# A change to a kernel

A Trainium2 kernel in Tile for eight cores. Each change is traced through the code before it is run; then its result is given, and at the end why.

## The inputs

From the reference program:

~~~python
D_MODEL = 2048
BATCH = 1
SEQ = 256
DEPTH = 1
EPS = 1e-6
CONV_A_WIDTH = D_MODEL
CONV_A_K = 3
SSM_EXPAND = 2
SSM_D_INNER = SSM_EXPAND * D_MODEL
SSM_HEAD_DIM = 64
SSM_HEADS = SSM_D_INNER // SSM_HEAD_DIM
SSM_GROUPS = 8
SSM_STATE = 128
SSM_CONV_K = 4
SSM_CONV_DIM = SSM_D_INNER + 2 * SSM_GROUPS * SSM_STATE
SSM_CHUNK = 128
SSM_NORM_GROUP = SSM_D_INNER // SSM_GROUPS
D_FF = -(-(8 * D_MODEL) // (3 * 256)) * 256
OFF_GATE_A = 0
OFF_GATE_B = D_MODEL
OFF_A = 2 * D_MODEL
OFF_Z = OFF_A + 3 * CONV_A_WIDTH
OFF_XBC = OFF_Z + SSM_D_INNER
OFF_DT = OFF_XBC + SSM_CONV_DIM
IN_COLS = OFF_DT + SSM_HEADS
kernel_name = "hybrid_shortconv_ssd_gated_block"
_drawn_inputs = setup_float32
def setup_float32(seed: int = 0) -> dict:
    key = jax.random.key(0)
    ks = jax.random.split(key, 20)
    L, D = DEPTH, D_MODEL
    f32 = jnp.float32
    def nrm(k, shape, fan_in):
        return jax.random.normal(k, shape, f32) * (fan_in ** -0.5)
    def gain(k, shape):
        return 1.0 + 0.02 * jax.random.normal(k, shape, f32)
    dt0 = jnp.exp(jax.random.uniform(ks[7], (L, SSM_HEADS), f32) * (np.log(0.1) - np.log(0.001)) + np.log(0.001))
    dt_bias = dt0 + jnp.log(-jnp.expm1(-dt0))
    a_log = jnp.log(jax.random.uniform(ks[8], (L, SSM_HEADS), f32, 1.0, 16.0))
    return {
        "x": jax.random.normal(ks[0], (BATCH, SEQ, D), f32),
        "norm_mix_g": gain(ks[1], (L, D)),
        "w_in": nrm(ks[2], (L, D, IN_COLS), D),
        "conv_a_w": nrm(ks[3], (L, CONV_A_K, CONV_A_WIDTH), CONV_A_K),
        "w_out_a": nrm(ks[4], (L, CONV_A_WIDTH, D), CONV_A_WIDTH),
        "ssm_conv_w": nrm(ks[5], (L, SSM_CONV_K, SSM_CONV_DIM), SSM_CONV_K),
        "ssm_conv_b": 0.02 * jax.random.normal(ks[6], (L, SSM_CONV_DIM), f32),
        "dt_bias": dt_bias,
        "a_log": a_log,
        "d_skip": gain(ks[9], (L, SSM_HEADS)),
        "ssm_norm_g": gain(ks[10], (L, SSM_D_INNER)),
        "w_out_ssm": nrm(ks[11], (L, SSM_D_INNER, D), SSM_D_INNER),
        "w_o": nrm(ks[12], (L, D, D), D),
        "norm_ffn_g": gain(ks[13], (L, D)),
        "w_ffn_gate": nrm(ks[14], (L, D, D_FF), D),
        "w_ffn_up": nrm(ks[15], (L, D, D_FF), D),
        "w_ffn_down": nrm(ks[16], (L, D_FF, D), D_FF),
        "norm_final_g": gain(ks[17], (D,)),
    }
def setup_float32(seed=0):
    import zlib
    import numpy as np
    out = dict(_drawn_inputs(seed))
    spreads = {}
    factors = {'ssm_conv_b': 4.327,
     'd_skip': 7.763,
     'ssm_norm_g': 5.948,
     'norm_ffn_g': 4.508,
     'norm_final_g': 2.825}
    for name, (base, spread) in spreads.items():
        noise = np.random.default_rng([zlib.crc32(name.encode()), seed]).standard_normal(out[name].shape)
        drawn = base * np.exp(spread * noise) if base else spread * noise
        out[name] = __import__('jax').numpy.asarray(drawn.astype(out[name].dtype))
    for name, factor in factors.items():
        out[name] = (out[name] * factor).astype(out[name].dtype)
    return out
def setup_inputs():
    return {k: jnp.asarray(v).astype(jnp.bfloat16) for k, v in setup_float32(0).items()}
~~~

## The kernel

This version passes the check below.

~~~python
import concourse.bass as bass
from concourse import mybir
BF = mybir.dt.bfloat16
F32 = mybir.dt.float32
ALU = mybir.AluOpType
AF = mybir.ActivationFunctionType
AX = mybir.AxisListType
EPS = 1e-6
CORES = [list(range(8))]
def input_shard_spec():
    a = ("core_a", "core_b", "hbm")
    last = (None, a)
    col = (None, None, a)
    return {
        "w_out_a": col, "w_out_ssm": col, "w_o": col,
        "w_ffn_gate": col, "w_ffn_up": col, "w_ffn_down": col,
        "conv_a_w": col, "ssm_norm_g": last, "d_skip": last, "dt_bias": last,
        "a_log": last, "norm_ffn_g": last, "norm_final_g": (a,),
    }
def bc(ap, axis, n):
    ap = ap.unsqueeze(axis)
    shape = list(ap.shape)
    shape[axis] = n
    return ap.broadcast_to(shape)
def kernel(tc, ins, outs):
    nc = tc.nc
    out = outs[0][0]
    x_d = ins["x"][0]
    w_in = ins["w_in"][0].rearrange("(j p) c -> p j c", p=128)
    V, S, P, T, SY = nc.vector, nc.scalar, nc.gpsimd, nc.tensor, nc.sync
    OFF_CB, OFF_A = 2048, 4096
    OFF_Z, OFF_XBC, OFF_DT = 10240, 14336, 20480
    from contextlib import ExitStack
    with ExitStack() as st:
        cpool = st.enter_context(tc.tile_pool(name="const", bufs=1))
        wpool = st.enter_context(tc.tile_pool(name="w", bufs=10))
        act = st.enter_context(tc.tile_pool(name="act", bufs=1))
        tmp = st.enter_context(tc.tile_pool(name="tmp", bufs=2))
        acc = st.enter_context(tc.tile_pool(name="acc", bufs=4, space=bass.MemoryType.PSUM))
        segp = st.enter_context(tc.tile_pool(name="segp", bufs=1, space=bass.MemoryType.PSUM))
        sm = st.enter_context(tc.tile_pool(name="sm", bufs=2, space=bass.MemoryType.PSUM))
        def ct(shape, dt, name):
            return cpool.tile(shape, dt, name=name)
        def at(shape, dt, name):
            return act.tile(shape, dt, name=name)
        def tt(shape, dt, name, bufs=None):
            n = mybir.dt.size(dt)
            for d in shape[1:]:
                n *= d
            tag = "t1k" if n <= 1032 else "t2k" if n <= 2048 else "t4k"
            return tmp.tile(shape, dt, name=name, tag=tag, bufs={"t1k": 8, "t2k": 3, "t4k": 1}[tag])
        def wt(name):
            return wpool.tile([128, 16, 256], BF, name=name, tag="w")
        def bank(shape, dt, name):
            return acc.tile(shape, dt, name=name, tag="acc")
        def small(shape, dt, name):
            return sm.tile(shape, dt, name=name, tag="sm")
        RB = at([128, 12288], BF, "RB")
        MRF = at([128, 4128], BF, "MRF")
        HGX = at([128, 6144], BF, "HGX")
        YA = RB[:, 0:4096].rearrange("p (r i f) -> p r i f", r=8, i=2)
        YB = [RB[:, 4096 * c + 4096:4096 * c + 8192].rearrange("p (r i f) -> p r i f", r=8, i=4) for c in range(2)]
        AR = [RB[:, 5120 * c:5120 * c + 5120] for c in range(2)]
        ARA = [a[:, 0:2048].rearrange("p (r j f) -> p r j f", r=8, j=2) for a in AR]
        ARB = [a[:, 2048:5120].rearrange("p (r j f) -> p r j f", r=8, j=3) for a in AR]
        ARH = [RB[0:64, 10240 + 1024 * c:11264 + 1024 * c].rearrange("p (r f) -> p r f", r=8) for c in range(2)]
        MR = [MRF[:, 2048 * c:2048 * c + 2048].rearrange("p (r i f) -> p r i f", r=8, i=2) for c in range(2)]
        FO = [MRF[:, 2064 * c:2064 * c + 2064].rearrange("p (r f) -> p r f", r=8) for c in range(2)]
        HG = [HGX[:, 3072 * c:3072 * c + 3072].rearrange("p (r i f) -> p r i f", r=8, i=3) for c in range(2)]
        x_sb = HGX[:, 0:4096].rearrange("p (t d) -> p t d", t=2)
        xr = x_d.rearrange("(t p) d -> p t d", p=128)
        for q in range(4):
            S.dma_start(out=x_sb[:, :, 512 * q:512 * q + 512], in_=xr[:, :, 512 * q:512 * q + 512])
        S.preload_act_table_set("natural_log_exp_and_others")
        stg = ct([58, 128], BF, "stg")
        SY.dma_start(out=stg[0:16, :], in_=ins["norm_mix_g"][0].rearrange("(r c) -> r c", c=128))
        pid = SY.partition_id()
        ident = ct([128, 128], BF, "ident")
        identf = ct([128, 128], F32, "identf")
        tri = ct([128, 128], BF, "tri")
        slow = ct([128, 128], BF, "slow")
        ones = ct([128, 128], BF, "ones")
        onesf = ct([128, 128], F32, "onesf")
        nhalf = ct([128, 2], F32, "nhalf")
        hp = ct([128, 3, 8], BF, "hp")
        with tc.manual_schedule(engines={mybir.EngineType.Pool, mybir.EngineType.DVE}):
            V.memset(ones[:], 1.0)
            V.memset(onesf[:], 1.0)
            V.memset(nhalf[:], -0.5)
            P.affine_select(out=ident[:], in_=ones[:], compare_op=ALU.is_equal, fill=0.0, base=0, pattern=[[-1, 128]], channel_multiplier=1)
            for n, k in enumerate(["dt_bias", "a_log"]):
                P.dma_start(out=hp[:, n, :], in_=ins[k][:].broadcast_to([128, 8]))
            gpid = P.partition_id()
            cw = ins["ssm_conv_w"][0]
            cbv = ins["ssm_conv_b"][0].rearrange("(o c) -> o c", o=1)
            for k in range(4):
                P.dma_start(out=stg[22 + 4 * k:26 + 4 * k, :], in_=cw[k:k + 1, bass.ds(gpid * 512, 512)].rearrange("k (i c) -> (k i) c", c=128))
            P.dma_start(out=stg[46:50, :], in_=cbv[:, bass.ds(gpid * 512, 512)].rearrange("k (i c) -> (k i) c", c=128))
            for n in range(2):
                P.dma_start(out=stg[38 + 4 * n:42 + 4 * n, :], in_=cw[:, bass.ds(gpid * 128 + 4096 + 1024 * n, 128)])
            P.dma_start(out=stg[50:52, :], in_=cbv.rearrange("o (n c) -> (o n) c", c=1024)[4:6, bass.ds(gpid * 128, 128)])
            P.dma_start(out=stg[16:22, :], in_=ins["conv_a_w"][0].rearrange("k (i c) -> (k i) c", c=128))
            P.affine_select(out=identf[:], in_=onesf[:], compare_op=ALU.is_equal, fill=0.0, base=0, pattern=[[-1, 128]], channel_multiplier=1)
            P.affine_select(out=tri[:], in_=ones[:], compare_op=ALU.is_ge, fill=0.0, base=0, pattern=[[1, 128]], channel_multiplier=-1)
            P.affine_select(out=slow[:], in_=ones[:], compare_op=ALU.is_gt, fill=0.0, base=0, pattern=[[-1, 128]], channel_multiplier=1)
            P.dma_start(out=stg[52:56, :], in_=ins["ssm_norm_g"][0].rearrange("(r c) -> r c", c=128))
            P.dma_start(out=hp[:, 2, :], in_=ins["d_skip"][:].broadcast_to([128, 8]))
            P.dma_start(out=stg[56:58, :], in_=ins["norm_ffn_g"][0].rearrange("(r c) -> r c", c=128))
        loads = []
        def ld(out, in_):
            r = SY.dma_start(out=out, in_=in_)
            loads.append(r)
            if len(loads) > 14:
                tc.add_manual_dep(r.ins, loads[-4].ins.name, mybir.DependencyInfo(mybir.DependencyClass.Sync, mybir.DependencyReason.DATA), reason="pace")
        wdt = ct([128, 16, 8], BF, "wdt")
        ld(out=wdt[:], in_=w_in[:, :, bass.ds(pid * 8 + OFF_DT, 8)])
        wxs = [wt("wxs0"), wt("wxs1")]
        wz = [wt("wz0"), wt("wz1")]
        wbc = wt("wbc")
        for q in range(4):
            ks = slice(4 * q, 4 * q + 4)
            for i in range(2):
                ld(out=wxs[i][:, ks, :], in_=w_in[:, ks, bass.ds(pid * 512 + OFF_XBC + 256 * i, 256)])
        def load_in(t, off, width=256, c0=0):
            for q in range(2):
                ks = slice(8 * q, 8 * q + 8)
                ld(out=t[:, ks, c0:c0 + width], in_=w_in[:, ks, bass.ds(off, width)])
        def load_st(t, src, c0, width):
            for q in range(2):
                ks = slice(8 * q, 8 * q + 8)
                ld(out=t[:, ks, 0:width], in_=src[:, ks, c0:c0 + width])
        load_in(wz[0], pid * 512 + OFF_Z)
        load_in(wbc, pid * 128 + OFF_XBC + 4096, 128, 0)
        load_in(wbc, pid * 128 + OFF_XBC + 5120, 128, 128)
        load_in(wz[1], pid * 512 + OFF_Z + 256)
        wc, wh, wb = wt("wc"), wt("wh"), wt("wb")
        load_in(wc, pid * 256 + OFF_A + 2048)
        load_in(wh, pid * 256 + OFF_A + 4096)
        load_in(wb, pid * 256 + OFF_A)
        wga, wgb = wt("wga"), wt("wgb")
        load_in(wga, pid * 256)
        load_in(wgb, pid * 256 + OFF_CB)
        xo = ct([128, 2, 256], BF, "xo")
        ld(out=xo[:], in_=xr[:, :, bass.ds(pid * 256, 256)])
        gfin = ct([128, 256], BF, "gfin")
        ld(out=gfin[:], in_=ins["norm_final_g"][:].rearrange("(o c) -> o c", o=1).broadcast_to([128, 256]))
        wos, woa, wwo = [wt("wos0"), wt("wos1")], wt("woa"), wt("wwo")
        osr = ins["w_out_ssm"][0].rearrange("(j p) c -> p j c", p=128)
        for i in range(2):
            load_st(wos[i], osr[:, 16 * i:16 * i + 16, :], 0, 256)
        load_st(woa, ins["w_out_a"][0].rearrange("(j p) c -> p j c", p=128), 0, 256)
        load_st(wwo, ins["w_o"][0].rearrange("(j p) c -> p j c", p=128), 0, 256)
        wg, wu = [], []
        gr = ins["w_ffn_gate"][0].rearrange("(j p) c -> p j c", p=128)
        ur = ins["w_ffn_up"][0].rearrange("(j p) c -> p j c", p=128)
        for i, (c0, wd) in enumerate([(448, 256), (0, 256), (256, 256)]):
            wg.append(wt(f"wg{i}"))
            load_st(wg[-1], gr, c0, wd)
            wu.append(wt(f"wu{i}"))
            load_st(wu[-1], ur, c0, wd)
        ORD = (4, 0, 1, 2, 3)
        wdn = []
        dr = ins["w_ffn_down"][0].rearrange("(r k) c -> r k c", k=704)
        for n, j in enumerate(ORD):
            if n % 2 == 0:
                wdn.append(wt(f"wdn{n}"))
            ld(out=wdn[n // 2][:, 8 * (n % 2):8 * (n % 2) + 8, :],
                         in_=dr[:, 128 * j:128 * j + 128, :].rearrange("r p c -> p r c"))
            if n == 1:
                wd5 = ct([128, 4, 256], BF, "wd5")
                d5 = ins["w_ffn_down"][0].rearrange("(q h k) c -> h k q c", h=2, k=704)
                for h in range(2):
                    ld(out=wd5[64 * h:64 * h + 64, :, :], in_=d5[h, 640:704, :, :])
        st.enter_context(tc.manual_schedule(engines={mybir.EngineType.PE, mybir.EngineType.DVE, mybir.EngineType.Activation, mybir.EngineType.Pool}))
        gm = ct([128, 16], F32, "gm")
        pg = small([128, 16], BF, "pg")
        T.transpose(pg[:], stg[0:16, :], ident[0:16, 0:16])
        V.tensor_copy(gm[:], pg[:])
        xT = at([128, 16, 256], BF, "xT")
        ssx = ct([128, 2, 4], F32, "ssx")
        pdt = small([128, 2, 8], F32, "pdt")
        for q in range(4):
            px = bank([128, 4, 256], BF, "px")
            for k in range(4):
                for t in range(2):
                    T.transpose(px[:, k, 128 * t:128 * t + 128], x_sb[:, t, 512 * q + 128 * k:512 * q + 128 * k + 128], ident[:])
            for k in range(0, 4, 2):
                j = 4 * q + k
                V.tensor_tensor(xT[:, j:j + 2, :], px[:, k:k + 2, :], bc(gm[:, j:j + 2], 2, 256), ALU.mult)
        for q in range(4):
            for t in range(2):
                junk = tt([128, 512], BF, "junk")
                S.activation(junk[:], x_sb[:, t, 512 * q:512 * q + 512], AF.Square, accum_out=ssx[:, t, q:q + 1])
        ctx1 = tc.collective(replica_groups=CORES, shared_outs=[RB[:], MRF[:], HGX[:]], sems=7)
        cc = ctx1.__enter__()
        nsem = [0]
        def send(dst, src, pat):
            s = cc.sems[nsem[0]]
            nsem[0] += 1
            inc = cc.remote_dma_broadcast_einops(dst, src, remote_sem=s, repeat=pat)
            cc.wait_inc(s, inc, acquire=[dst])
        for j in range(16):
            for t in range(2):
                T.matmul(pdt[:, t, :], xT[:, j, 128 * t:128 * t + 128], wdt[:, j, :], start=(j == 0 and t == 0), stop=(j == 15 and t == 1), skip_group_check=True)
        dgs = {}
        def rdiag(v, n):
            P.tensor_tensor(v[:], v[:], nhalf[:, 0:n], ALU.pow)
            dg = tt([128, n, 128], F32, "dg")
            for t in range(n):
                V.tensor_scalar(dg[:, t, :], identf[:], v[:, t:t + 1], None, ALU.mult)
            dgs[v.name] = dg
        def rows(v, n):
            pr = small([128, n * 128], F32, "prow")
            T.matmul(pr[:], onesf[:], dgs[v.name][:].rearrange("p a b -> p (a b)"), start=True, stop=True)
            return pr
        ssum = ct([128, 2], F32, "ssum")
        rc = ct([128, 2], F32, "rc")
        V.tensor_reduce(ssum[:], ssx[:], AX.X, ALU.add)
        V.tensor_scalar(rc[:], ssum[:], 1.0 / 2048, EPS, ALU.mult, ALU.add)
        rdiag(rc, 2)
        rb = ct([128, 256], F32, "rb")
        rb2 = ct([128, 256], F32, "rb2")
        dv = ct([128, 2, 8], F32, "dv")
        for t in range(2):
            V.scalar_tensor_tensor(dv[:, t, :], pdt[:, t, :], rc[:, t:t + 1], hp[:, 0, :], ALU.mult, ALU.add)
        dn = ct([128, 2, 8], F32, "dn")
        V.scalar_tensor_tensor(dn[:], dv[:], -1.0, dv[:], ALU.mult, ALU.min)
        ea = ct([128, 8], F32, "ea")
        S.activation(ea[:], hp[:, 1, :], AF.Exp)
        de = ct([128, 2, 8], F32, "de")
        S.activation(de[:], dn[:], AF.Exp)
        dl = ct([128, 2, 8], F32, "dl")
        S.activation(dl[:], de[:], AF.Ln, bias=1.0)
        dt = ct([128, 2, 8], F32, "dt")
        V.scalar_tensor_tensor(dt[:], dv[:], 0.0, dl[:], ALU.max, ALU.add)
        la = ct([128, 2, 8], F32, "la")
        V.scalar_tensor_tensor(la[:], dt[:], -1.0, bc(ea[:], 1, 2), ALU.mult, ALU.mult)
        lab = ct([128, 8], BF, "lab")
        V.tensor_copy(lab[:], la[:, 0, :])
        mv = [at([128, 8, 128], BF, f"mv{c}") for c in range(2)]
        for c in range(2):
            for h in range(8):
                V.tensor_scalar(mv[c][:, h, :], tri[:], la[:, c, h:h + 1], None, ALU.mult)
        pa = [bank([128, 2, 256], F32, f"pa{i}") for i in range(2)]
        for j in range(16):
            if j == 12:
                prb = rows(rc, 2)
                V.tensor_copy(rb[:], prb[:])
            for m in range(4):
                w = wxs[m // 2][:, j, 128 * (m % 2):128 * (m % 2) + 128]
                T.matmul(pa[m // 2][:, m % 2, :], w, xT[:, j, :], start=(j == 0 and m % 2 == 0), stop=(j == 15 and m % 2 == 1), skip_group_check=True)
        prm = ct([128, 58], F32, "prm")
        pp = small([128, 58], BF, "pp")
        T.transpose(pp[:], stg[:], ident[0:58, 0:58])
        V.tensor_copy(prm[:], pp[:])
        caw = lambda k, i: prm[:, 16 + 2 * k + i:17 + 2 * k + i]
        scw = lambda k, i: prm[:, 22 + 4 * k + i:23 + 4 * k + i] if i < 4 else prm[:, 38 + 4 * (i - 4) + k:39 + 4 * (i - 4) + k]
        scb = lambda i: prm[:, 46 + i:47 + i]
        sng = lambda i: prm[:, 52 + i:53 + i]
        fng = lambda i: prm[:, 56 + i:57 + i]
        ub = at([128, 6, 259], BF, "ub")
        V.memset(ub[:, :, 0:3], 0.0)
        ch = at([128, 2, 258], BF, "ch")
        V.memset(ch[:, :, 0:2], 0.0)
        xs = at([128, 6, 256], BF, "xs")
        def evac_a(i, ps):
            V.tensor_tensor(ub[:, 2 * i:2 * i + 2, 3:259], ps[:], bc(rb[:], 1, 2), ALU.mult)
        def conv(i, split):
            cv = tt([128, 256], F32, "cv")
            if split:
                S.activation(cv[:], ub[:, i, 0:256], AF.Identity, bias=scb(i), scale=scw(0, i))
            else:
                V.tensor_scalar(cv[:], ub[:, i, 0:256], scw(0, i), scb(i), ALU.mult, ALU.add)
            for k in range(1, 4):
                V.scalar_tensor_tensor(cv[:], ub[:, i, k:k + 256], scw(k, i), cv[:], ALU.mult, ALU.add)
            S.activation(xs[:, i, :], cv[:], AF.Silu)
        E = [at([128, 8, 128], BF, f"E{c}") for c in range(2)]
        ecs = at([128, 8, 128], BF, "ecs")
        def decay(dst, lhs, c):
            ps = segp.tile([128, 8, 128], F32, name="seg", tag="seg")
            for q in range(2):
                T.matmul(ps[:, 4 * q:4 * q + 4, :], lhs[:], mv[c][:, 4 * q:4 * q + 4, :], start=True, stop=True)
            S.activation(dst[:], ps[:], AF.Exp)
        def proj_half(ps, wtile, m):
            for j in range(16):
                T.matmul(ps[:, m, :], wtile[:, j, 128 * m:128 * m + 128], xT[:, j, :], start=(j == 0), stop=(j == 15))
        def proj(wtile, name):
            ps = bank([128, 2, 256], F32, name)
            for m in range(2):
                proj_half(ps, wtile, m)
            return ps
        for i in range(2):
            evac_a(i, pa[i])
        pde = small([128, 8], F32, "pde")
        T.matmul(pde[:], slow[:], lab[:], start=True, stop=True)
        dend = ct([128, 8], F32, "dend")
        S.activation(dend[:], pde[:], AF.Exp)
        xw = ct([128, 8], F32, "xw")
        V.tensor_tensor(xw[:], dend[:], dt[:, 0, :], ALU.mult)
        pz = [None, None]
        pz[0] = bank([128, 2, 256], F32, "pz0")
        decay(E[0], slow, 0)
        proj_half(pz[0], wz[0], 0)
        decay(E[1], slow, 1)
        proj_half(pz[0], wz[0], 1)
        decay(ecs, ones, 1)
        for i in range(4):
            conv(i, i > 1)
        pbc = proj(wbc, "pbc")
        evac_a(2, pbc)
        for i in (4, 5):
            conv(i, True)
        sz = at([128, 4, 256], BF, "sz")
        def zgate(i):
            zz = tt([128, 2, 256], BF, "zz")
            V.tensor_tensor(zz[:], pz[i][:], bc(rb[:], 1, 2), ALU.mult)
            S.activation(sz[:, 2 * i:2 * i + 2, :], zz[:], AF.Silu)
        BT, CT = xs[:, 4, :], xs[:, 5, :]
        xdt = [at([128, 8, 64], BF, f"xdt{c}") for c in range(2)]
        xdd = at([128, 8, 64], BF, "xdd")
        for c in range(2):
            px = small([128, 8, 64], BF, "pxs")
            for i in range(4):
                T.transpose(px[:, 2 * i:2 * i + 2, :], xs[:, i, 128 * c:128 * c + 128], ident[:])
            V.tensor_tensor(xdt[c][:], px[:], bc(dt[:, c, :], 2, 64), ALU.mult)
            if c == 0:
                V.tensor_tensor(xdd[:], px[:], bc(xw[:], 2, 64), ALU.mult)
        dcol = ct([128, 4], F32, "dcol")
        hpd = hp[:, 2, :].rearrange("p (i two) -> p two i", two=2)
        for h in range(2):
            P.tensor_copy(dcol[64 * h:64 * h + 64, :], hpd[64 * h:64 * h + 64, h, :])
        dsk = ct([128, 4, 128], BF, "dsk")
        for i in range(4):
            P.tensor_scalar(dsk[:, i, :], ident[:], dcol[:, i:i + 1], None, ALU.mult)
        zgate(0)
        pz[1] = proj(wz[1], "pz1")
        pcb = small([128, 2, 128], F32, "pcb")
        for c in range(2):
            T.matmul(pcb[:, c, :], BT[:, 128 * c:128 * c + 128], CT[:, 128 * c:128 * c + 128], start=True, stop=True)
        cbm = ct([128, 2, 128], BF, "cbm")
        V.tensor_tensor(cbm[:], pcb[:], bc(tri[:], 1, 2), ALU.mult)
        pbt = small([128, 128], BF, "pbt")
        T.transpose(pbt[:], BT[:, 0:128], ident[:])
        bt = ct([128, 128], BF, "bt")
        S.activation(bt[:], pbt[:], AF.Copy)
        M = E
        V.tensor_tensor(M[0][:], E[0][:], bc(cbm[:, 0, :], 1, 8), ALU.mult)
        V.tensor_tensor(M[1][:], E[1][:], bc(cbm[:, 1, :], 1, 8), ALU.mult)
        cex = ecs
        V.tensor_tensor(cex[:], ecs[:], bc(CT[:, 128:256], 1, 8), ALU.mult)
        zgate(1)
        pc = proj(wc, "pc")
        c1 = at([128, 2, 256], F32, "c1")
        V.tensor_tensor(rb2[:], rb[:], rb[:], ALU.mult)
        V.tensor_tensor(c1[:], pc[:], bc(rb2[:], 1, 2), ALU.mult)
        pst = small([128, 512], F32, "pst")
        T.matmul(pst[:], bt[:], xdd[:].rearrange("p a b -> p (a b)"), start=True, stop=True)
        stt = at([128, 512], BF, "stt")
        S.activation(stt[:], pst[:], AF.Copy)
        ybm = [at([128, 4, 128], BF, f"ybm{c}") for c in range(2)]
        ph = bank([128, 2, 256], F32, "ph")
        yzgs, ycs = [], []
        def y_mm(c):
            cs = slice(128 * c, 128 * c + 128)
            py = small([128, 4, 128], F32, "py")
            for i in range(4):
                T.matmul(py[:, i, :], dsk[:, i, :], xs[:, i, cs], start=(i == 0), stop=False, skip_group_check=True)
            for h in range(8):
                o = py[64 * (h % 2):64 * (h % 2) + 64, h // 2, :]
                T.matmul(o, xdt[c][:, h, :], M[c][:, h, :], start=False, stop=(c == 0), skip_group_check=True)
                if c == 1:
                    T.matmul(o, stt[:, 64 * h:64 * h + 64], cex[:, h, :], start=False, stop=True, skip_group_check=True)
            yz = tt([128, 4, 128], BF, "yz")
            V.tensor_tensor(yz[:], py[:], sz[:, :, cs], ALU.mult)
            ysq = tt([128, 4, 128], BF, "ysq")
            S.activation(ysq[:], yz[:], AF.Square)
            yzg = tt([128, 4, 128], BF, "yzg")
            for i in range(4):
                S.activation(yzg[:, i, :], yz[:, i, :], AF.Copy, scale=sng(i))
            yzgs.append(yzg)
            return ysq
        def y_sum(c, ysq):
            pss = small([128, 1], F32, "pss")
            for i in range(4):
                T.matmul(pss[:], ysq[:, i, :], ones[:, 0:1], start=(i == 0), stop=(i == 3))
            yc = tt([128, 1], F32, f"yc{c}")
            V.tensor_scalar(yc[:], pss[:], 1.0 / 512, EPS, ALU.mult, ALU.add)
            ycs.append(yc)
        def ysend(c):
            yr = rows(ycs[c], 1)
            V.tensor_tensor(ybm[c][:], yzgs[c][:], bc(yr[:], 1, 4), ALU.mult)
            send(YB[c], ybm[c][:], "R p i f -> S p R i f")
        q0 = y_mm(0)
        proj_half(ph, wh, 0)
        y_sum(0, q0)
        q1 = y_mm(1)
        rdiag(ycs[0], 1)
        proj_half(ph, wh, 1)
        ysend(0)
        y_sum(1, q1)
        rdiag(ycs[1], 1)
        pb = bank([128, 2, 256], F32, "pb")
        proj_half(pb, wb, 0)
        ysend(1)
        V.tensor_tensor(ch[:, :, 2:258], ph[:], c1[:], ALU.mult)
        cva = []
        for i in range(2):
            cv = tt([128, 256], F32, "cva")
            S.activation(cv[:], ch[:, i, 0:256], AF.Copy, scale=caw(0, i))
            for k in range(1, 3):
                V.scalar_tensor_tensor(cv[:], ch[:, i, k:k + 256], caw(k, i), cv[:], ALU.mult, ALU.add)
            V.tensor_tensor(cv[:], cv[:], rb[:], ALU.mult)
            cva.append(cv)
        proj_half(pb, wb, 1)
        yam = at([128, 2, 256], BF, "yam")
        for i in range(2):
            V.tensor_tensor(yam[:, i, :], pb[:, i, :], cva[i][:], ALU.mult)
        send(YA, yam[:], "R p i f -> S p R i f")
        xoT = at([128, 2, 256], BF, "xoT")
        pxo = small([128, 2, 256], BF, "pxo")
        for m in range(2):
            for t in range(2):
                T.transpose(pxo[:, m, 128 * t:128 * t + 128], xo[:, t, 128 * m:128 * m + 128], ident[:])
        S.activation(xoT[:], pxo[:], AF.Copy)
        tg = [at([128, 2, 2, 128], F32, f"tg{c}") for c in range(2)]
        def gates(c):
            cs = slice(128 * c, 128 * c + 128)
            ps = bank([128, 2, 2, 128], F32, "pg")
            for n, w in enumerate((wgb, wga)):
                for m in range(2):
                    for j in range(16):
                        T.matmul(ps[:, n, m, :], w[:, j, 128 * m:128 * m + 128], xT[:, j, cs], start=(j == 0), stop=(j == 15))
            gs = tt([128, 4, 128], F32, "gs")
            V.tensor_tensor(gs[:], ps[:].rearrange("p a b f -> p (a b) f"), bc(rb[:, cs], 1, 4), ALU.mult)
            S.activation(tg[c][:], gs[:].rearrange("p (a b) f -> p a b f", a=2), AF.Tanh, scale=0.5)
        po = [None, None]
        def out_ssm(c):
            po[c] = bank([128, 2, 2, 128], F32, "po")
            for m in range(2):
                ms = slice(128 * m, 128 * m + 128)
                for k in range(32):
                    T.matmul(po[c][:, 0, m, :], wos[k // 16][:, k % 16, ms], YB[c][:, k // 4, k % 4, :], start=(k == 0), stop=(k == 31))
        def out_a(c):
            cs = slice(128 * c, 128 * c + 128)
            for m in range(2):
                ms = slice(128 * m, 128 * m + 128)
                for k in range(16):
                    T.matmul(po[c][:, 1, m, :], woa[:, k, ms], YA[:, k // 2, k % 2, cs], start=(k == 0), stop=(k == 15))
            t1 = tt([128, 2, 2, 128], F32, "t1")
            V.scalar_tensor_tensor(t1[:], tg[c][:], 1.0, po[c][:], ALU.add, ALU.mult)
            mm = tt([128, 2, 128], BF, "mm")
            V.tensor_tensor(mm[:], t1[:, 0], t1[:, 1], ALU.add)
            send(MR[c], mm[:], "R p i f -> S p R i f")
        hT = [at([128, 2, 128], BF, f"hT{c}") for c in range(2)]
        def w_o(c):
            cs = slice(128 * c, 128 * c + 128)
            pw = bank([128, 2, 128], F32, "pw")
            for m in range(2):
                for k in range(16):
                    T.matmul(pw[:, m, :], wwo[:, k, 128 * m:128 * m + 128], MR[c][:, k // 2, k % 2, :], start=(k == 0), stop=(k == 15))
            V.scalar_tensor_tensor(hT[c][:], pw[:], 0.5, xoT[:, :, cs], ALU.mult, ALU.add)
            hm = tt([128, 3, 128], BF, "hm")
            sq = tt([128, 2, 128], F32, "sq")
            S.activation(sq[:], hT[c][:], AF.Square)
            for m in range(2):
                V.tensor_scalar(hm[:, m, :], hT[c][:, m, :], fng(m), None, ALU.mult)
            V.tensor_tensor(hm[:, 2, :], sq[:, 0, :], sq[:, 1, :], ALU.add)
            send(HG[c], hm[:], "R p i f -> S p R i f")
        q2 = at([128, 2, 128], F32, "q2")
        fa = [at([128, 5, 128], BF, f"fa{c}") for c in range(2)]
        fh = [at([64, 128], BF, f"fh{c}") for c in range(2)]
        qc = [tt([128, 1], F32, f"qc{c}") for c in range(2)]
        def ffn_sum(c):
            pq = small([128, 1], F32, "pq")
            for r in range(8):
                T.matmul(pq[:], HG[c][:, r, 2, :], ones[:, 0:1], start=(r == 0), stop=(r == 7))
            V.tensor_scalar(qc[c][:], pq[:], 1.0 / 2048, EPS, ALU.mult, ALU.add)
        def ffn_rows(c):
            rdiag(qc[c], 1)
            pr = rows(qc[c], 1)
            V.tensor_copy(q2[:, c, :], pr[:])
        def gu_half(c):
            p5 = bank([128, 128], F32, "p5")
            for k in range(16):
                for n, w in enumerate((wg[0], wu[0])):
                    T.matmul(p5[64 * n:64 * n + 64, :], w[:, k, 192:256], HG[c][:, k // 2, k % 2, :], start=(k == 0), stop=(k == 15))
            def evac():
                g5 = tt([64, 128], F32, "g5")
                V.tensor_tensor(g5[:], p5[0:64, :], q2[0:64, c, :], ALU.mult)
                s5 = tt([64, 128], F32, "s5")
                S.activation(s5[:], g5[:], AF.Silu)
                V.tensor_tensor(s5[:], s5[:], q2[0:64, c, :], ALU.mult)
                V.tensor_tensor(fh[c][:], p5[64:128, :], s5[:], ALU.mult)
            return evac
        def gu(c, n):
            u, c0 = ((0, 64), (1, 0), (1, 128), (2, 0), (2, 128))[n]
            ms = slice(c0, c0 + 128)
            ps = bank([128, 2, 128], F32, "pgu")
            for i, w in enumerate((wg[u], wu[u])):
                for k in range(16):
                    T.matmul(ps[:, i, :], w[:, k, ms], HG[c][:, k // 2, k % 2, :], start=(k == 0), stop=(k == 15))
            def evac():
                g = tt([128, 2, 128], BF, "gu")
                V.tensor_tensor(g[:], ps[:], bc(q2[:, c, :], 1, 2), ALU.mult)
                sg = tt([128, 128], BF, "sg")
                S.activation(sg[:], g[:, 0, :], AF.Silu)
                V.tensor_tensor(fa[c][:, n, :], sg[:], g[:, 1, :], ALU.mult)
            return evac
        gates(0)
        gates(1)
        out_ssm(0)
        out_a(0)
        out_ssm(1)
        w_o(0)
        out_a(1)
        ffn_sum(0)
        ev = gu(0, 0)
        ffn_rows(0)
        ev()
        gu(0, 1)()
        w_o(1)
        ctx1.__exit__(None, None, None)
        A5 = [at([128, 4, 128], BF, f"A5{c}") for c in range(2)]
        with tc.collective(replica_groups=CORES, shared_outs=[RB[:], MRF[:]], sems=8) as cc:
            nsem[0] = 0
            def send_h(c):
                send(ARH[c], fh[c][:], "R p f -> S p R f")
            def merge(c):
                src = ARH[c].rearrange("p (q h) f -> p h q f", h=2)
                for h in range(2):
                    V.tensor_copy(A5[c][64 * h:64 * h + 64, :, :], src[:, h])
            send(ARA[0], fa[0][:, 0:2, :], "R p j f -> S p R j f")
            gu_half(0)()
            send_h(0)
            for n in range(2, 5):
                gu(0, n)()
            send(ARB[0], fa[0][:, 2:5, :], "R p j f -> S p R j f")
            ffn_sum(1)
            ev = gu_half(1)
            ffn_rows(1)
            ev()
            send_h(1)
            for n in range(0, 2):
                gu(1, n)()
            send(ARA[1], fa[1][:, 0:2, :], "R p j f -> S p R j f")
            merge(0)
            for n in range(2, 5):
                gu(1, n)()
            send(ARB[1], fa[1][:, 2:5, :], "R p j f -> S p R j f")
            merge(1)
            fm = [at([128, 258], BF, f"fm{c}") for c in range(2)]
            for c in range(2):
                pd = bank([128, 256], F32, "pd")
                for q in range(4):
                    T.matmul(pd[:], A5[c][:, q, :], wd5[:, q, :], start=(q == 0), stop=False)
                for m in range(2):
                    T.matmul(pd[:, 128 * m:128 * m + 128], hT[c][:, m, :], ident[:], start=False, stop=False, skip_group_check=True)
                for n in range(5):
                    a = ARA[c][:, :, n, :] if n < 2 else ARB[c][:, :, n - 2, :]
                    for r in range(8):
                        T.matmul(pd[:], a[:, r, :], wdn[n // 2][:, 8 * (n % 2) + r, :], start=False, stop=(n == 4 and r == 7))
                fq = tt([128, 256], F32, "fq")
                fss = tt([128, 1], F32, "fss")
                S.activation(fq[:], pd[:], AF.Square, accum_out=fss[:])
                V.tensor_tensor(fm[c][:, 0:256], pd[:], gfin[:], ALU.mult)
                V.tensor_copy(fm[c][:, 256:257], fss[:])
                V.tensor_tensor(fm[c][:, 257:258], fss[:], fm[c][:, 256:257], ALU.subtract)
                send(FO[c], fm[c][:], "R p f -> S p R f")
            for c in range(2):
                fs = tt([128, 1], F32, "fs")
                V.tensor_reduce(fs[:], FO[c][:, :, 256:258], AX.XY, ALU.add)
                V.tensor_scalar(fs[:], fs[:], 1.0 / 2048, EPS, ALU.mult, ALU.add)
                P.tensor_tensor(fs[:], fs[:], nhalf[:, 0:1], ALU.pow)
                ob = tt([128, 8, 256], BF, "ob")
                V.tensor_scalar(ob[:, 0:4, :], FO[c][:, 0:4, 0:256], fs[:], None, ALU.mult)
                S.activation(ob[:, 4:8, :], FO[c][:, 4:8, 0:256], AF.Copy, scale=fs[:])
                for e, eng in enumerate((SY, S)):
                    eng.dma_start(out=out[128 * c:128 * c + 128, 1024 * e:1024 * e + 1024], in_=ob[:, 4 * e:4 * e + 4, :].rearrange("p r f -> p (r f)"))
~~~

## The check

Each version is built for the chip and then run in the instruction-level simulator with its race detector on. The run must end, and the outputs must be finite and agree with the reference within bounds. A version can fail by a data race, a semaphore race, a deadlock, NaN or inf, wrong values, a read of memory that it has not written, or a refusal by the build. The simulator fills memory that was never written with NaN and refuses most reads of bytes that still belong to an earlier tile. Tile gives a tile its slot at its first write; tiles of one tag take their slots in the order in which the code first writes them, while other ready work may be reordered; a deadlock over slots is found when the kernel is built.

## Change 1, to the kernel above

~~~diff
--- before.py
+++ after.py
@@ -93,8 +93,7 @@
             gpid = P.partition_id()
             cw = ins["ssm_conv_w"][0]
             cbv = ins["ssm_conv_b"][0].rearrange("(o c) -> o c", o=1)
-            for k in range(4):
-                P.dma_start(out=stg[22 + 4 * k:26 + 4 * k, :], in_=cw[k:k + 1, bass.ds(gpid * 512, 512)].rearrange("k (i c) -> (k i) c", c=128))
+            P.dma_start(out=stg[22:38, :].rearrange("(k i) c -> k i c", i=4), in_=cw[:, bass.ds(gpid * 512, 512)].rearrange("k (i c) -> k i c", c=128))
             P.dma_start(out=stg[46:50, :], in_=cbv[:, bass.ds(gpid * 512, 512)].rearrange("k (i c) -> (k i) c", c=128))
             for n in range(2):
                 P.dma_start(out=stg[38 + 4 * n:42 + 4 * n, :], in_=cw[:, bass.ds(gpid * 128 + 4096 + 1024 * n, 128)])
@@ -107,11 +106,14 @@
             P.dma_start(out=hp[:, 2, :], in_=ins["d_skip"][:].broadcast_to([128, 8]))
             P.dma_start(out=stg[56:58, :], in_=ins["norm_ffn_g"][0].rearrange("(r c) -> r c", c=128))
         loads = []
-        def ld(out, in_):
+        def after(r, to):
+            tc.add_manual_dep(r.ins, to.ins.name, mybir.DependencyInfo(mybir.DependencyClass.Sync, mybir.DependencyReason.DATA), reason="pace")
+        def ld(out, in_, gate=None):
             r = SY.dma_start(out=out, in_=in_)
+            if len(loads) > 3:
+                after(r, loads[-4 if len(loads) < 12 else -3])
             loads.append(r)
-            if len(loads) > 14:
-                tc.add_manual_dep(r.ins, loads[-4].ins.name, mybir.DependencyInfo(mybir.DependencyClass.Sync, mybir.DependencyReason.DATA), reason="pace")
+            return r
         wdt = ct([128, 16, 8], BF, "wdt")
         ld(out=wdt[:], in_=w_in[:, :, bass.ds(pid * 8 + OFF_DT, 8)])
         wxs = [wt("wxs0"), wt("wxs1")]
@@ -122,13 +124,17 @@
             for i in range(2):
                 ld(out=wxs[i][:, ks, :], in_=w_in[:, ks, bass.ds(pid * 512 + OFF_XBC + 256 * i, 256)])
         def load_in(t, off, width=256, c0=0):
+            r = []
             for q in range(2):
                 ks = slice(8 * q, 8 * q + 8)
-                ld(out=t[:, ks, c0:c0 + width], in_=w_in[:, ks, bass.ds(off, width)])
+                r.append(ld(out=t[:, ks, c0:c0 + width], in_=w_in[:, ks, bass.ds(off, width)]))
+            return r
         def load_st(t, src, c0, width):
+            r = []
             for q in range(2):
                 ks = slice(8 * q, 8 * q + 8)
-                ld(out=t[:, ks, 0:width], in_=src[:, ks, c0:c0 + width])
+                r.append(ld(out=t[:, ks, 0:width], in_=src[:, ks, c0:c0 + width]))
+            return r
         load_in(wz[0], pid * 512 + OFF_Z)
         load_in(wbc, pid * 128 + OFF_XBC + 4096, 128, 0)
         load_in(wbc, pid * 128 + OFF_XBC + 5120, 128, 128)
@@ -141,21 +147,21 @@
         load_in(wga, pid * 256)
         load_in(wgb, pid * 256 + OFF_CB)
         xo = ct([128, 2, 256], BF, "xo")
-        ld(out=xo[:], in_=xr[:, :, bass.ds(pid * 256, 256)])
+        SY.dma_start(out=xo[:], in_=xr[:, :, bass.ds(pid * 256, 256)])
         gfin = ct([128, 256], BF, "gfin")
-        ld(out=gfin[:], in_=ins["norm_final_g"][:].rearrange("(o c) -> o c", o=1).broadcast_to([128, 256]))
+        SY.dma_start(out=gfin[:], in_=ins["norm_final_g"][:].rearrange("(o c) -> o c", o=1).broadcast_to([128, 256]))
         wos, woa, wwo = [wt("wos0"), wt("wos1")], wt("woa"), wt("wwo")
         osr = ins["w_out_ssm"][0].rearrange("(j p) c -> p j c", p=128)
         for i in range(2):
             load_st(wos[i], osr[:, 16 * i:16 * i + 16, :], 0, 256)
-        load_st(woa, ins["w_out_a"][0].rearrange("(j p) c -> p j c", p=128), 0, 256)
-        load_st(wwo, ins["w_o"][0].rearrange("(j p) c -> p j c", p=128), 0, 256)
-        wg, wu = [], []
+        g_woa = load_st(woa, ins["w_out_a"][0].rearrange("(j p) c -> p j c", p=128), 0, 256)
+        g_wwo = load_st(wwo, ins["w_o"][0].rearrange("(j p) c -> p j c", p=128), 0, 256)
+        wg, wu, g_wg = [], [], []
         gr = ins["w_ffn_gate"][0].rearrange("(j p) c -> p j c", p=128)
         ur = ins["w_ffn_up"][0].rearrange("(j p) c -> p j c", p=128)
         for i, (c0, wd) in enumerate([(448, 256), (0, 256), (256, 256)]):
             wg.append(wt(f"wg{i}"))
-            load_st(wg[-1], gr, c0, wd)
+            g_wg.append(load_st(wg[-1], gr, c0, wd))
             wu.append(wt(f"wu{i}"))
             load_st(wu[-1], ur, c0, wd)
         ORD = (4, 0, 1, 2, 3)
@@ -199,6 +205,7 @@
             nsem[0] += 1
             inc = cc.remote_dma_broadcast_einops(dst, src, remote_sem=s, repeat=pat)
             cc.wait_inc(s, inc, acquire=[dst])
+            return cc.last_trigger
         for j in range(16):
             for t in range(2):
                 T.matmul(pdt[:, t, :], xT[:, j, 128 * t:128 * t + 128], wdt[:, j, :], start=(j == 0 and t == 0), stop=(j == 15 and t == 1), skip_group_check=True)
@@ -265,12 +272,14 @@
         xs = at([128, 6, 256], BF, "xs")
         def evac_a(i, ps):
             V.tensor_tensor(ub[:, 2 * i:2 * i + 2, 3:259], ps[:], bc(rb[:], 1, 2), ALU.mult)
-        def conv(i, split):
-            cv = tt([128, 256], F32, "cv")
+        def conv0(i, split):
+            cv = tmp.tile([128, 256], F32, name="cv", tag="cv", bufs=4)
             if split:
                 S.activation(cv[:], ub[:, i, 0:256], AF.Identity, bias=scb(i), scale=scw(0, i))
             else:
                 V.tensor_scalar(cv[:], ub[:, i, 0:256], scw(0, i), scb(i), ALU.mult, ALU.add)
+            return cv
+        def conv(i, cv):
             for k in range(1, 4):
                 V.scalar_tensor_tensor(cv[:], ub[:, i, k:k + 256], scw(k, i), cv[:], ALU.mult, ALU.add)
             S.activation(xs[:, i, :], cv[:], AF.Silu)
@@ -304,12 +313,16 @@
         decay(E[1], slow, 1)
         proj_half(pz[0], wz[0], 1)
         decay(ecs, ones, 1)
-        for i in range(4):
-            conv(i, i > 1)
+        cvs = [conv0(i, i > 0) for i in range(4)]
+        for i in range(2):
+            conv(i, cvs[i])
         pbc = proj(wbc, "pbc")
+        conv(2, cvs[2])
         evac_a(2, pbc)
-        for i in (4, 5):
-            conv(i, True)
+        cvb = [conv0(i, True) for i in (4, 5)]
+        conv(4, cvb[0])
+        conv(5, cvb[1])
+        conv(3, cvs[3])
         sz = at([128, 4, 256], BF, "sz")
         def zgate(i):
             zz = tt([128, 2, 256], BF, "zz")
@@ -389,7 +402,7 @@
         def ysend(c):
             yr = rows(ycs[c], 1)
             V.tensor_tensor(ybm[c][:], yzgs[c][:], bc(yr[:], 1, 4), ALU.mult)
-            send(YB[c], ybm[c][:], "R p i f -> S p R i f")
+            return send(YB[c], ybm[c][:], "R p i f -> S p R i f")
         q0 = y_mm(0)
         proj_half(ph, wh, 0)
         y_sum(0, q0)
@@ -401,7 +414,9 @@
         rdiag(ycs[1], 1)
         pb = bank([128, 2, 256], F32, "pb")
         proj_half(pb, wb, 0)
-        ysend(1)
+        tr = ysend(1)
+        for r in g_woa:
+            after(r, tr)
         V.tensor_tensor(ch[:, :, 2:258], ph[:], c1[:], ALU.mult)
         cva = []
         for i in range(2):
@@ -415,7 +430,9 @@
         yam = at([128, 2, 256], BF, "yam")
         for i in range(2):
             V.tensor_tensor(yam[:, i, :], pb[:, i, :], cva[i][:], ALU.mult)
-        send(YA, yam[:], "R p i f -> S p R i f")
+        tr = send(YA, yam[:], "R p i f -> S p R i f")
+        for r in g_wwo:
+            after(r, tr)
         xoT = at([128, 2, 256], BF, "xoT")
         pxo = small([128, 2, 256], BF, "pxo")
         for m in range(2):
@@ -450,7 +467,10 @@
             V.scalar_tensor_tensor(t1[:], tg[c][:], 1.0, po[c][:], ALU.add, ALU.mult)
             mm = tt([128, 2, 128], BF, "mm")
             V.tensor_tensor(mm[:], t1[:, 0], t1[:, 1], ALU.add)
-            send(MR[c], mm[:], "R p i f -> S p R i f")
+            tr = send(MR[c], mm[:], "R p i f -> S p R i f")
+            if c == 0:
+                for r in g_wg[1]:
+                    after(r, tr)
         hT = [at([128, 2, 128], BF, f"hT{c}") for c in range(2)]
         def w_o(c):
             cs = slice(128 * c, 128 * c + 128)
~~~

### Trace

1. The diff, in order.
 - Four Pool DMAs into `stg[22:38]` become one, with the destination viewed as `(k i) c -> k i c`.
 - `ld` paces from the fifth load, and a helper `after` is added. `gate=None` is never used.
 - `load_in` and `load_st` return their DMA handles.
 - `xo` and `gfin` leave the paced list.
 - `g_woa`, `g_wwo` and `g_wg` keep handles.
 - `send` returns `cc.last_trigger`.
 - `conv` splits into `conv0` and `conv`, with new tag "cv", `bufs=4`.
 - The conv order becomes 0, 1, 2, 4, 5, 3.
 - `ysend` returns the trigger. The woa loads are tied to `ysend(1)`, the wwo loads to the YA send, and the `wg[1]` loads to the `MR[0]` send.

2. The `stg` DMA, by index. The old form for k wrote rows 22+4k to 25+4k, with row 22+4k+i holding `cw[k, 512*gpid + 128*i + c]`. The new destination element (k,i,c) is row 22+4k+i, and the source element is the same. At k=0, i=0 this is row 22; at k=2, i=1, row 31; at k=3, i=3, row 37. Shapes are [4,4,128] on both sides. `scw(k,i)` reads column 22+4k+i of `prm`, so the index map is unchanged.

3. Is that destination pattern legal? Its dim 0 steps four rows and its dim 1 steps one row. The Trainium skill's DMA page warns that an SBUF-side pattern whose non-leading dim steps whole partitions builds and runs, but the chip takes the partition from dim 0 only, so bytes go astray. Here k and i are adjacent: 4 rows times 4 with a 1-row step is one run of 16 rows, so the pattern can be flattened to one partition dim of 16. Whether lowering folds it, and whether the simulator reads it flat, is not settled by the printed lines. Read literally per partition, rows 23 to 25 and others stay unwritten, and `T.transpose(pp[:], stg[:], ...)` would read NaN. Read flat, the values are exact. The page says such a DMA builds, so a refusal is not indicated. This remains open.

4. Pacing. With `loads` of length 4, load 4 waits on load 0; at length 11, load 11 waits on load 7; from length 12, load 12 waits on `loads[-3]`, load 9. Every target was issued earlier, so this chain has no cycle. `xo` and `gfin` have their own const tiles and are read by later instructions through tracked dependencies. Taking them off the list removes only pacing.

5. The forward edges. Could a load wait for something that needs that load? First writes of tag "w" run: wxs0, wxs1, wz0, wbc, wz1, wc, wh, wb, wga, wgb (1 to 10), then wos0, wos1, woa, wwo, wg0, wu0, wg1, wu1, wg2, wu2, wdn0, wdn2 and wdn4.
 - woa is 13th. `ysend(1)` needs wxs, wz, wbc, wc, wh and wb; the last matmuls printed before it are `proj_half(pb, wb, 0)`. All are among tiles 1 to 8. No cycle.
 - wwo is 14th. The YA send needs wb's second half and `cva`. No cycle.
 - wg1 is 17th. The `MR[0]` send needs wga, wgb, wos, woa, YA and `YB[0]`, tiles at most 13. No cycle.

6. Could the waits stall SY ahead of something needed? SY is absent from the manual-schedule engine list, and the loads behind woa are only wwo, the FFN weights and the later wd5, none used before the gated sends. wg0 and wu0 precede wg1, so `gu(0, 0)` has its weights; `gu(0, 1)` uses `wg[1]` and comes after `out_a(0)` in PE order. Slots: 17 tiles need seven releases, and tiles 1 to 7 are all last read before `out_ssm(0)`. The slot order stays acyclic.

7. Across cores, each edge waits on a local trigger, and a trigger needs no peer's gated load for the same step. YB from a peer depends on that peer's tiles 1 to 8. The cross-core chain goes forward only.

8. `cc.last_trigger` must expose `.ins` as DMA results do. Its definition is not printed, so nothing can be charged to it.

9. The conv tiles. cv0 is written on VectorE, cv1 to cv3 on ScalarE; cv4 needs a released slot. ScalarE order: three Identity, Silu 0, 1, 2, Identity 4, 5, Silu 4, 5, 3. VectorE order: cv0, taps 0, taps 1, taps 2, `evac_a(2)`, taps 4, 5, 3. cv4 takes cv0's slot after Silu 0, and cv5 takes cv1's after Silu 1; both Silus precede in ScalarE order and their taps precede `evac_a(2)`. Only cv3 lives across, so at most four are held. Closed by that ordering.

10. Do conv inputs exist? Channels 0 to 3 read `ub` after `evac_a(0)` and `evac_a(1)`; 4 and 5 after `evac_a(2)`. `xs[:, 3]` is written last, and its first reader is the px transposes after the whole group. The Identity on ScalarE takes [128,1] fp32 bias and scale, an accepted form.

11. Space, in bytes per partition padded to 32: w 81920; act 95456; tmp 8192 + 6144 + 4096 + 4096 = 22528; const 11040. The total is 210944 against about 208 KiB (224 KiB less 16 KiB). It leaves about 1,900, so the added 4096 fits, provided the collective reserves nothing further there.

12. Weighing. No cycle and no slot loop came out. The riskiest new access is the three-dim `stg` destination; a literal dim-0 treatment would give NaN or unwritten reads in `pp`, while the run of 16 adjacent rows makes the flat or folded reading exact. The space margin and `last_trigger` carry small risk. A pass is the likelier forecast, closed by rows 22+4k+i matching `scw`.

Verdict before the run: it passes the check (chance of passing: 66 in 100).

### Result

The version read memory that it had not written, or went out of bounds.

~~~text
concourse.bass_interp.WorkerFailure: Worker process crashed during simulation: 1 (exit code 1), 2 (exit code 1), 3 (exit code 1), 4 (exit code 1), 5 (exit code 1), 6 (exit code 1), 7 (exit code 1), 8 (exit code 1)
Worker 1 raised ValueError: stg_123: access pattern [[512, 4], [1, 512]] at element offset 2816, with 2-byte elements, spans bytes [0, 1024) of each partition, counted from the tensor's first byte there, but the tensor's bytes there are [0, 256). On trn2 a run past the end does not wrap into the next partition: it lands on whatever is allocated after the tensor in the same one. Keep the access inside the tensor, or allocate one tensor that covers the whole range
(The other workers' errors are in this exception's `raised`, and on stderr.)
~~~

## Trying a fix

Step 3 left this open. Offset 2816 is row 22 of `stg`; [512, 4] steps four rows, while [1, 512] merges i and c, running 1024 bytes inside a 256-byte row. Each DMA must keep rows in dim 0: four per-k DMAs do; source k and i cannot merge.

~~~diff
--- before.py
+++ after.py
@@ -94,5 +94,6 @@
             cw = ins["ssm_conv_w"][0]
             cbv = ins["ssm_conv_b"][0].rearrange("(o c) -> o c", o=1)
-            P.dma_start(out=stg[22:38, :].rearrange("(k i) c -> k i c", i=4), in_=cw[:, bass.ds(gpid * 512, 512)].rearrange("k (i c) -> k i c", c=128))
+            for k in range(4):
+                P.dma_start(out=stg[22 + 4 * k:26 + 4 * k, :], in_=cw[k:k + 1, bass.ds(gpid * 512, 512)].rearrange("k (i c) -> (k i) c", c=128))
             P.dma_start(out=stg[46:50, :], in_=cbv[:, bass.ds(gpid * 512, 512)].rearrange("k (i c) -> (k i) c", c=128))
             for n in range(2):
~~~

Each DMA now writes four adjacent rows of 256 bytes, so no run leaves its row, and rows 22 to 37 still match `scw`. No space or slot is added. The kernel had already reached simulation, so the build accepted `last_trigger`, the "cv" tiles and the forward edges. What remains is a race or stall from the new waits that the early crash hid; the traced order makes that unlikely. Chance of passing: 86 in 100.

The patched version passed the check.

The patched version passes, so the run confirms that per-k destinations of four one-step rows cure the fault; it was not run on a chip. The patch gives up only the merging of four `stg` DMAs into one. The pacing, the trigger edges, the "cv" tiles and the new conv order stay and passed together, none of them tested alone.

## Why change 1 failed

The deciding rule stands in the message and in the Trainium skill's DMA page: an SBUF-side DMA takes its partition from dim 0 alone and does not wrap. Before the change each destination `stg[22 + 4 * k:26 + 4 * k, :]` stepped one row per partition and kept its run inside that row. A chip would be harmed too: by that page the transfer runs and writes to unrelated bytes.

The trace in hindsight. Step 3 reached the place and cited the rule, then held that "the pattern can be flattened to one partition dim of 16" and left it open. The printed view shows i and c to be just as adjacent (128 elements of step 1 against a step of 128), and k is dim 0, so nothing kept the i step on partitions. The length of each partition's run could have been compared with a row before the run.

Step 2 compared only flat indices, while by the cited page dim 0 alone decides the partition. Its row 31 for k=2, i=1 is therefore false: that element stays on partition 30, past the end of the row, and the index map is not unchanged. Step 12 then let the flat reading carry the forecast. Step 3's alternative, NaN in `pp`, would also come later than the out-of-bounds access at the DMA itself. The space total in step 11 recounts to 210944 bytes and stands. The patched version shows that the rest of the change passes once this destination is mended.

To carry over. When several SBUF-side DMAs are merged through a rearranged destination, write out its step and count per dim: only dim 0 may move between partitions, and the later dims must fit within one row of the tensor. The DMA page exempts only a destination walked through a DGE shape register, which may step partitions in later dims.
